# A change to a kernel

A Trainium2 kernel in raw Bass. Each change is traced through the code before it is run; then its result is given, and at the end why.

## The inputs

From the reference program:

~~~python
D_MODEL = 2048
BATCH = 1
SEQ = 256
DEPTH = 2
N_MIXERS = 2
GRID_W = 64
NORM_EPS = 1e-6
MLSTM_HEADS = 4
MLSTM_V_DIM = D_MODEL // MLSTM_HEADS
MLSTM_QK_DIM = MLSTM_V_DIM // 2
MLSTM_CHUNK = 128
MLSTM_F_BIAS_LO = 3.0
MLSTM_F_BIAS_HI = 6.0
MLSTM_IN = 2 * MLSTM_HEADS * MLSTM_QK_DIM + 2 * MLSTM_HEADS * MLSTM_V_DIM + 4 * MLSTM_HEADS
ATTN_HEAD_DIM = 128
ATTN_Q_HEADS = D_MODEL // ATTN_HEAD_DIM
ATTN_KV_HEADS = 4
ATTN_GROUPS = ATTN_Q_HEADS // ATTN_KV_HEADS
ATTN_Q_BLOCK = 128
ROPE_THETA = 10000.0
ATTN_IN = (ATTN_Q_HEADS + 2 * ATTN_KV_HEADS) * ATTN_HEAD_DIM
PEER_HEADS = 8
PEER_N_KEYS = 128
PEER_EXPERTS = PEER_N_KEYS ** 2
PEER_TOPK = 16
PEER_QUERY_DIM = 256
PEER_HALF = PEER_QUERY_DIM // 2
PEER_TOKEN_BLOCK = 128
PEER_V_SCALE = PEER_HEADS ** -0.5
kernel_name = "hybrid_mlstm_axialgqa_peer_encoder"
_drawn_inputs = setup_inputs
def setup_inputs(seed: int = 0) -> dict:
    key = jax.random.key(seed)
    ks = jax.random.split(key, 17)
    n_a = (DEPTH + N_MIXERS - 1) // N_MIXERS
    n_b = DEPTH // N_MIXERS
    f32 = jnp.float32
    nrm = lambda k, shape, scale: jax.random.normal(k, shape, f32) * scale
    gain = lambda k, shape: 1.0 + 0.05 * jax.random.normal(k, shape, f32)
    nq = ATTN_Q_HEADS * ATTN_HEAD_DIM
    f_bias = jnp.linspace(MLSTM_F_BIAS_LO, MLSTM_F_BIAS_HI, MLSTM_HEADS, dtype=f32)
    base = jnp.array([0.0, 1.0, 0.0, 1.0], f32)[:, None] * f_bias[None, :]
    return {
        'x': nrm(ks[0], (BATCH, SEQ, D_MODEL), 1.0),
        'ln_mix': gain(ks[1], (DEPTH, D_MODEL)),
        'ln_ffn': gain(ks[2], (DEPTH, D_MODEL)),
        'mlstm_w_in': nrm(ks[3], (n_a, D_MODEL, MLSTM_IN), D_MODEL ** -0.5),
        'mlstm_gate_bias': base[None] + nrm(ks[4], (n_a, 4, MLSTM_HEADS), 0.1),
        'mlstm_head_norm': gain(ks[5], (n_a, MLSTM_HEADS, MLSTM_V_DIM)),
        'mlstm_w_out': nrm(ks[6], (n_a, MLSTM_HEADS * MLSTM_V_DIM, D_MODEL), (MLSTM_HEADS * MLSTM_V_DIM) ** -0.5),
        'attn_w_in': nrm(ks[7], (n_b, D_MODEL, ATTN_IN), D_MODEL ** -0.5),
        'attn_q_norm': gain(ks[8], (n_b, ATTN_HEAD_DIM)),
        'attn_k_norm': gain(ks[9], (n_b, ATTN_HEAD_DIM)),
        'attn_w_out': nrm(ks[10], (n_b, nq, D_MODEL), nq ** -0.5),
        'peer_wq': nrm(ks[11], (DEPTH, D_MODEL, PEER_HEADS * PEER_QUERY_DIM), D_MODEL ** -0.5),
        'peer_k1': nrm(ks[12], (DEPTH, PEER_N_KEYS, PEER_HALF), PEER_HALF ** -0.5),
        'peer_k2': nrm(ks[13], (DEPTH, PEER_N_KEYS, PEER_HALF), PEER_HALF ** -0.5),
        'peer_u': nrm(ks[14], (DEPTH, PEER_EXPERTS, D_MODEL), D_MODEL ** -0.5),
        'peer_v': nrm(ks[15], (DEPTH, PEER_EXPERTS, D_MODEL), PEER_V_SCALE),
    }
def setup_inputs(seed=0):
    import zlib
    import numpy as np
    out = dict(_drawn_inputs(seed))
    spreads = {}
    factors = {'attn_q_norm': 4.857, 'attn_k_norm': 4.643}
    for name, (base, spread) in spreads.items():
        noise = np.random.default_rng([zlib.crc32(name.encode()), seed]).standard_normal(out[name].shape)
        drawn = base * np.exp(spread * noise) if base else spread * noise
        out[name] = __import__('jax').numpy.asarray(drawn.astype(out[name].dtype))
    for name, factor in factors.items():
        out[name] = (out[name] * factor).astype(out[name].dtype)
    return out
~~~

## The kernel

This version passes the check below. Parts that the changes do not touch are left out, as marked.

~~~python
import concourse.bass as bass
from concourse import mybir
from contextlib import ExitStack
import numpy as np
F32 = mybir.dt.float32
F32R = mybir.dt.float32r
U32 = mybir.dt.uint32
ALU = mybir.AluOpType
ACT = mybir.ActivationFunctionType
AX = mybir.AxisListType
P = 128
GRID_W = 64
# ... lines 13 to 64 left out
def trunk_kernel(nc, consts, x, ln_mix, ln_ffn, m_w_in, m_gate_bias, m_head_norm, m_w_out,
# ... lines 66 to 68 left out
    NB = x.shape[1] // P
# ... lines 70 to 78 left out
    CH = 512
    QK = KT // 4
    SLOT = QK * CH
    RING = 12
    NU = 10
    ND, NG = 3, 6
    DENSE = 1024
    UNITS = NB * HEADS
    assert SLOT == D and NB == 2 and T == 256 and M_V == CH and DH == P
    with ExitStack() as ctx:
# ... lines 89 to 103 left out
        arena = sb_placed("arena", 3 * NB * D + 2 * D)
# ... lines 105 to 133 left out
        banks = [ctx.enter_context(nc.psum_tensor(f"bank{i}", [P, CH], F32)) for i in range(8)]
        acc, trb, mis = banks[0:4], banks[4:6], banks[6:8]
# ... lines 136 to 168 left out
        vd_landed = [sem(f"vd_landed{s}") for s in range(ND)]
# ... lines 170 to 173 left out
        wb_full, wb_out = sem("wb_full"), sem("wb_out")
        vd_used, vg_added = sem("vd_used"), sem("vg_added")
        ahead_landed = [sem(f"ahead_landed{i}") for i in range(4)]
        diag_ready, ahead_used, ahead_added = sem("diag_ready"), sem("ahead_used"), sem("ahead_added")
        keys_landed = [sem(f"keys_landed{j}") for j in range(4)]
        bank_done = sem("bank_done")
        gates_ready = sem("gates_ready")
        x_out, stored = sem("x_out"), sem("stored")
        mproj = arena[:, 0:3 * NB * D].rearrange("p (b n) -> p b n", b=NB)
        m_v = mproj[:, :, 2 * NQK:2 * NQK + NV]
        m_o = mproj[:, :, 2 * NQK + NV:2 * NQK + 2 * NV]
        m_h = mproj[:, :, 0:NV]
        m_qkT = ring_sb[:, 10 * SLOT:12 * SLOT].rearrange("p (k t) -> p k t", t=T)
        def m_D(u):
            return mproj[:, u // 8, (u % 8) * T:(u % 8 + 1) * T]
        m_PT = ring[11].rearrange("p (h s t) -> p h s t", h=M_HEADS, s=NB)
        gate_rows = sb("gate_rows", 8 * 32)
        g_sb, gf, ge, gd, gr, gz, gz2, gp = (gate_rows[:, i * 32:(i + 1) * 32] for i in range(8))
        gls, ga, gB = sb("gls", 16), sb("ga", 16), sb("gB", 16)
        aT = keysT[0:8, 0:T]
        a_rows = nc.dram_tensor("a_rows", [8, T], F32, kind="Internal").ap()
        m_M, m_negM, m_nm, m_en, m_den, m_dn, m_rr = (sb(f"m_stat{i}", 16) for i in range(7))
        h_ssq, h_ms, h_r = sb("h_ssq", 8), sb("h_ms", 8), sb("h_r", 8)
        h_junk = ring[10][:, 0:CH]
        h_bank = [acc[0], acc[1], mis[0], mis[1]]
        H_ORDER = [(b, h) for b in range(NB) for h in range(M_HEADS - 1)] + [(b, M_HEADS - 1) for b in range(NB)]
        def h_count(g):
            return H_ORDER.index((g // 4, g % 4)) + 1
        a_k = arena[:, 0:1024].rearrange("p (b n) -> p b n", b=NB)
        a_v = arena[:, 1024:2048].rearrange("p (b n) -> p b n", b=NB)
        a_q = [arena[:, 2048 + i * 1024:3072 + i * 1024].rearrange("p (b n) -> p b n", b=NB) for i in range(2)]
        a_sq = arena[:, 4096:5120]
        a_t1 = arena[:, 5120:6144].rearrange("p (b h d) -> p b h d", b=NB, d=DH)
        a_t2 = arena[:, 6144:7168].rearrange("p (b h d) -> p b h d", b=NB, d=DH)
        a_qT = arena[:, 7168:11264].rearrange("p (k t) -> p k t", t=T)
        a_gcos, a_gsin = ([[shared[:, m * 512 + (2 * i + b) * P:m * 512 + (2 * i + b + 1) * P] for b in range(NB)]
                           for i in range(2)] for m in range(2))
        a_kT = ring[10][:, 0:A_KV * T].rearrange("p (k t) -> p k t", t=T)
        a_P = [ring[11][:, i * 512:(i + 1) * 512].rearrange("p (b s) -> p b s", b=NB) for i in range(2)]
        a_PT = [ring[11][:, 1024 + i * 512:1024 + (i + 1) * 512].rearrange("p (s t) -> p s t", s=NB) for i in range(2)]
        a_mx, a_nmx, a_sum, a_rs = (sb(f"a_stat{i}", 4) for i in range(4))
        q_ssq, q_ms, q_r = sb("q_ssq", 8), sb("q_ms", 8), sb("q_r", 40)
        def q_scale(n, b, h=None):
            at = 8 * n + 4 * b
            return q_r[:, at:at + 4] if h is None else q_r[:, at + h:at + h + 1]
        scores = actT_sb[:, :]
        scores_bh = scores.rearrange("p (b r) -> p b r", b=NB)
        wq_odd = [arena[:, (4 + i) * D:(5 + i) * D].rearrange("p (k n) -> p k n", n=2 * P) for i in range(2)]
        wq_even = [wq_more[:, i * D:(i + 1) * D].rearrange("p (k n) -> p k n", n=2 * P) for i in range(2)]
        taken = [0]
        def tile(cols, dt=F32):
            taken[0] += cols
            assert taken[0] <= M_ALL
            t = shared[:, taken[0] - cols:taken[0]]
            return t.bitcast(dt) if dt is not F32 else t
        q_T, onehot = tile(2 * 2 * P), tile(512)
        sq_junk = onehot
        scur, srep, cand, crep = tile(2 * P), tile(2 * P), tile(256), tile(256)
        t_val, t_idx, t_idf = tile(32), tile(32, U32), tile(32)
        c_top, c_pos, c_ab, sel_if = tile(16), tile(16, U32), tile(32, U32), tile(32)
        negmax, g_exp, g_sum, g_rec = tile(1), tile(16), tile(1), tile(1)
        gates = [tile(16), tile(16)]
        idx_first = sb("idx_first", 8, U32)
        idx_all = [sb(f"idx_all{b}", P, U32) for b in range(NB)]
        pair_all = [sb(f"pair_all{b}", 2 * P) for b in range(NB)]
        w_all = [gate_rows[:, b * P:(b + 1) * P] for b in range(NB)]
        dots = [tile(16), tile(16)]
        e_x2, e_t, e_th, e_p = (tile(16) for i in range(4))
        picks_T = q_T[:, 0:3 * P]
        LAYER_TILES = UNITS * TOPK
        PICKS = HEADS * TOPK
        assert PICKS == P
        rows_1 = actT_sb[:, 0:D]
        experts_W = [arena[:, 0:P * P], ring_sb[:, 0:P * P]]
        GROUP = 4
        GROUPS = P // GROUP
        spread = [gain[:, i * CH:(i + 1) * CH].rearrange("p (t e) -> p t e", e=P) for i in range(4)]
        spread += [rows_1[:, i * CH:(i + 1) * CH].rearrange("p (t e) -> p t e", e=P) for i in range(4)]
        onehot_2, weighted_1 = spread[0::2], spread[1::2]
        DEPTH = [2, 4]
        def wait_spread(eng, l, b, g):
            if g >= DEPTH[b]:
                eng.wait_ge(wb_full, (2 * l + b) * GROUPS + g - DEPTH[b] + 1)
            elif b or l:
                eng.wait_ge(wb_full, (2 * l + b) * GROUPS)
        d_slot = [ring[8 + i] for i in range(ND)]
        g_slot = ([actT_sb[:, D + i * DENSE:D + (i + 1) * DENSE] for i in range(2)]
                  + [ring[11][:, i * DENSE:(i + 1) * DENSE] for i in range(2)]
                  + [actT_sb[:, i * DENSE:(i + 1) * DENSE] for i in range(2)])
        N_AHEAD = 28
        ahead_slot = [ring[10 + i // 2][:, i % 2 * DENSE:(i % 2 + 1) * DENSE] for i in range(4)]
        AHEAD_AT = [(HEADS + 1 + v // 4) * TOPK + (0, 5, 8, 11)[v % 4] for v in range(N_AHEAD)]
        diag = [keysT[:, i * P:(i + 1) * P] for i in range(2)]
        G_ORDER = [(b, p + N_AHEAD * (1 - b)) for p in range(PICKS - N_AHEAD) for b in range(NB)]
        G_ORDER += [(1, p) for p in range(PICKS - N_AHEAD, PICKS)]
        G_ALL = len(G_ORDER)
        G_LAST = [max(j for j in range(G_ALL) if G_ORDER[j][0] == b) for b in range(NB)]
        G_SAME = [max([-1] + [i for i in range(j) if G_ORDER[i][0] == G_ORDER[j][0]]) for j in range(G_ALL)]
        G_SLOT = [j % NG for j in range(G_ALL)]
        G_USE = [G_SLOT[:j].count(G_SLOT[j]) for j in range(G_ALL)]
        G_BEFORE = [max([-1] + [i for i in range(j) if G_SLOT[i] == G_SLOT[j]]) for j in range(G_ALL)]
        def value_landed(l, j):
            return 16 * (l * G_SLOT.count(G_SLOT[j]) + G_USE[j] + 1)
        D_PAIRS = P // 2
        def uses(i, l, slots, per_layer):
            return l * sum(1 for t in range(per_layer) if t % slots == i % slots) + i // slots + 1
        FIRST_QUERY_SLOT = 5
        wq0_slot = [ring[2 * FIRST_QUERY_SLOT + i].rearrange("p (k n) -> p k n", n=2 * P) for i in range(2)]
        GR = {}
        n_groups = 0
        for name, n in (("n0", 8), ("qk", 8), ("a", 1), ("pt", M_HEADS), ("h", 8), ("n1", 8), ("t0", 2), ("n2", 8),
                        ("akT", 2), ("aqT", 6), ("apt_a", 8), ("aqT_last", 2), ("apt_b", A_HEADS - 8), ("n3", 8), ("t1", 2)):
            GR[name] = n_groups
            n_groups += n
        def apt(h):
            return GR["apt_a"] + h if h < 8 else GR["apt_b"] + h - 8
        def aqT(g):
            return GR["aqT"] + g if g < 6 else GR["aqT_last"] + g - 6
        def group_filled(pe, g):
            return tr_full[g % 2]
        def wait_bank(pe, g):
            if g >= 2:
                pe.wait_ge(tr_out[g % 2], g // 2)
        def wait_groups(eng, first, n):
            for par in range(2):
                last = max((g for g in range(first, first + n) if g % 2 == par), default=None)
                if last is not None:
                    eng.wait_ge(tr_out[par], last // 2 + 1)
        def copy_group(eng, copy, g, dst, cols=512, rows=P):
            eng.wait_ge(tr_full[g % 2], g // 2 + 1)
            src = trb[g % 2][0:rows, 0:cols]
            if len(dst.shape) == 3:
                src = src.rearrange("p (k t) -> p k t", t=dst.shape[2])
            copy(dst, src).then_inc(tr_out[g % 2], 1)
        FIRST_ROWS = [(0, 0), (0, 1), (1, 0), (1, 1), (0, 2), (1, 2), (0, 3), (1, 3)]
        def norm_dst(g, of, name=None):
            b, q = FIRST_ROWS[g] if name == "n0" else (g // 4, g % 4)
            return of[:, 4 * q:4 * q + 4, b * P:(b + 1) * P]
        def y_group(l, c, b):
            return GR[f"n{2 * l + 1}"] + 2 * c + b
        def copy_y(eng, copy, l, c, b):
            copy_group(eng, copy, y_group(l, c, b), yT[:, 4 * c:4 * c + 4, b * P:(b + 1) * P])
        assert all(y_group(l, 0, 0) % 2 for l in range(2))
# ... lines 317 to 373 left out
        def _(sp):
            sp.dma_start(xb[0][:, 0:CH], x[0, 0:P, 0:CH]).then_inc(x0_first_in, 16)
            def load_quarter(w, columns, dst, j, landed=w_landed):
                sp.dma_start(dst.rearrange("p (k n) -> p k n", n=CH),
                             w[j * CH:(j + 1) * CH, columns].rearrange("(k p) n -> p k n", p=P)).then_inc(landed[j], 16)
            def load_chunks(w, first, n, column=0, skip=0):
                with sp.Fori(skip, n) as c:
                    for j in range(4):
                        sp.wait_ge(w_used, c * 4 + (4 * first + j + 1))
                        load_quarter(w, bass.ds(c * CH + column * CH, CH), ring[2 * j], j)
# ... lines 384 to 402 left out
            def load_dense(l):
                for p in range(D_PAIRS):
# ... lines 405 to 407 left out
                    if p >= ND:
                        sp.wait_ge(vd_used, l * D_PAIRS + p - ND + 1)
                    sp.dma_start(d_slot[p % ND], vd_tab[l][p]).then_inc(vd_landed[p % ND], 16)
                    if l == 0 and p in KEYS_BEHIND:
                        j = KEYS_BEHIND.index(p)
                        sp.wait_ge(vd_used, 24 + 8 * j)
                        load_quarter(a_w_in[0], slice(4 * CH, 5 * CH), w_raw(16, j), j, keys_landed)
                        sp.sem_inc(w_landed[j], 16)
            KEYS_BEHIND = [28 + 8 * j for j in range(4)]
            load_quarter(m_w_in[0], slice(0, CH), ring[0], 0)
            sp.dma_start(xb[0][:, CH:D], x[0, 0:P, CH:D]).then_inc(x_in[0], 16)
            sp.dma_start(gain[:, CH:D], ln_mix[0, CH:D].partition_broadcast(P)).then_inc(gain_in, 16)
            load_quarter(m_w_in[0], slice(0, CH), ring[2], 1)
            sp.dma_start(xb[1], x[0, P:2 * P, :]).then_inc(x_in[1], 16)
            for j in range(2, 4):
                load_quarter(m_w_in[0], slice(0, CH), ring[2 * j], j)
# ... lines 424 to 430 left out
            sp.wait_ge(vd_used, D_PAIRS - 1)
            load_quarter(a_w_in[0], slice(5 * CH, 6 * CH), w_raw(17, 0), 0)
            sp.wait_ge(vg_added, G_ALL)
            load_quarter(a_w_in[0], slice(5 * CH, 6 * CH), w_raw(17, 1), 1)
            for j in range(2, 4):
                sp.wait_ge(w_used, 4 * 17 + j + 1)
                load_quarter(a_w_in[0], slice(5 * CH, 6 * CH), w_raw(17, j), j)
# ... lines 438 to 442 left out
            for b in range(NB):
                sp.wait_ge(vg_added, G_ALL + G_LAST[b] + 1)
                sp.dma_start(out[0, b * P:(b + 1) * P, DENSE:D], xb[b][:, DENSE:D]).then_inc(stored, 16)
            for b in range(NB):
                for n in range(2):
                    sp.wait_ge(x_out, 2 * NB + 2 * b + n + 1)
                    sp.dma_start(out[0, b * P:(b + 1) * P, n * CH:(n + 1) * CH],
                                 xb[b][:, n * CH:(n + 1) * CH]).then_inc(stored, 16)
            sp.wait_ge(stored, 16 * 6)
        @block.gpsimd
        def _(pool):
            pool_engine[0] = pool
            minus_half = const[:, C_POW:C_POW + 8]
            def first_rows():
                for b in range(NB):
                    for q in range(4):
# ... lines 459 to 466 left out
                        cols = slice(q * CH, (q + 1) * CH)
# ... lines 468 to 471 left out
            def norm(s, blocks=range(NB)):
                for b in blocks:
# ... lines 474 to 508 left out
            def values(l, j):
# ... lines 510 to 514 left out
                if j == 4:
                    pool.wait_ge(wb_full, (2 * l + 2) * GROUPS)
# ... lines 517 to 541 left out
        def _(act):
# ... lines 543 to 558 left out
            def square_part(l, c, b):
# ... lines 560 to 563 left out
                nc.scalar.activation(sq_junk, xb[b][:, c * CH:(c + 1) * CH], ACT.Square,
# ... lines 565 to 577 left out
            def project_chunk(dst, pair, par, func=ACT.Copy, split=split_ahead):
                c = pair * 2 + par
                split(c)
                for b in range(NB):
# ... lines 582 to 585 left out
                    nc.scalar.activation(dst[:, b, bass.ds(pair * (2 * CH) + par * CH, CH)],
                                         acc[2 * par + b][:, :], func, scale=rstd[:, b:b + 1]).then_inc(acc_out, 1)
            def project(dst, c0, c1, func=ACT.Copy):
                with act.Fori(c0 // 2, c1 // 2) as pair:
                    for par in range(2):
                        project_chunk(dst, pair, par, func)
            act.dma_start(gain[:, 0:CH], gains[0][0:CH].partition_broadcast(P)).then_inc(gain_first_in, 16)
# ... lines 593 to 660 left out
            act.wait_ge(w_used, 4 + 4 * 12)
            hi_groups(act, copy, "h", [0])
            project_chunk(mproj, 5, 1, ACT.Sigmoid, split=lambda c: None)
            hi_groups(act, copy, "h", [1])
            hi_weights(act, 12, [2])
            hi_groups(act, copy, "h", range(2, 4))
            hi_weights(act, 12, [3])
            hi_groups(act, copy, "h", range(4, 8))
            act.wait_ge(h_ready, 8)
            load_gain(2)
            hi_weights(act, 13, range(3))
            output_chunks(0, 12)
            def peer(l):
                def router_query(h, blocks=slice(0, NB)):
                    n = h + (l * (HEADS + 1) + 1) if blocks != slice(0, 1) else l * (HEADS + 1)
                    lo, hi = blocks.start, blocks.stop
                    act.wait_ge(rq_full, n + 1)
                    q_t = [t.rearrange("p (s t) -> p s t", s=2)[:, :, lo * P:hi * P] for t in (q_T[:, :], mis[0][:, :])]
                    nc.scalar.copy(*q_t).then_inc(rq_out, 1)
                def router_scores(h, blocks=slice(0, NB)):
                    n = h + (l * (HEADS + 1) + 1) if blocks != slice(0, 1) else l * (HEADS + 1)
                    lo, hi = blocks.start, blocks.stop
                    act.wait_ge(sc_full, n + 1)
                    act.wait_ge(rstd_ready, 2 * (2 * l + 1) + hi)
                    for b in range(lo, hi):
                        dst = scur[:, :] if (h, hi) == (0, 1) else scores_bh[:, b, h * (2 * P):(h + 1) * (2 * P)]
                        last = nc.scalar.activation(dst, mis[1][:, b * 2 * P:(b + 1) * 2 * P], ACT.Copy,
                                                    scale=rstd[:, b:b + 1])
                    last.then_inc(sc_out, 1)
                def gate_exp(gu):
                    act.wait_ge(top_ready, gu + 1)
                    nc.scalar.activation(g_exp[:, :], c_top[:, :], ACT.Exp, bias=negmax[:, :],
                                         accum_out=g_sum[:, :]).then_inc(gexp_ready, 1)
                def picks_copied(b):
                    if b:
                        act.wait_ge(wb_full, (2 * l + 1) * GROUPS)
                    copy_group(act, copy, GR[f"t{l}"] + b, picks_T[:, :], cols=3 * P)
                def onehot_group(b, g):
                    wait_spread(act, l, b, g)
                    if g < 2:
                        at = GR[f"t{l}"] + b
                        act.wait_ge(tr_out[at % 2], at // 2 + 1)
                    if b == 0:
                        both = gain[:, 2 * (g % 2) * CH:2 * (g % 2 + 1) * CH]
                        for j in range(2 * GROUP):
                            t = (P if j < GROUP else 0) + GROUP * g + j % GROUP
                            st.did(nc.scalar.activation(both[:, j * P:(j + 1) * P], numbers, ACT.Abs,
                                                        bias=picks_T[:, t:t + 1], scale=-1.0))
                        st.need(st.n)
                        st.need(st.did(nc.scalar.activation(both, both, ACT.Relu, bias=1.0, scale=-1.0)))
                        for j in range(GROUP):
                            t = 2 * P + GROUP * g + j
                            last = nc.scalar.activation(weighted_1[g % 2][:, j, :], weighted_1[g % 2][:, j, :], ACT.Copy,
                                                        scale=picks_T[:, t:t + 1])
                            if j < GROUP - 1:
                                st.did(last)
                        last.then_inc(onehot_act, 1)
                        return
                    rows = onehot_2[g % DEPTH[b]]
                    for j in range(GROUP):
                        t = GROUP * g + j
                        st.did(nc.scalar.activation(rows[:, j, :], numbers, ACT.Abs,
                                                    bias=picks_T[:, P + t:P + t + 1], scale=-1.0))
                    st.need(st.n)
                    nc.scalar.activation(rows, rows, ACT.Relu, bias=1.0,
# ... lines 726 to 733 stand in the diff
                    else:
                        act.wait_ge(weight_done, l * UNITS + HEADS)
                    nc.scalar.activation(diag[v % 2], ident, ACT.Copy,
                                         scale=w_all[0][:, v:v + 1]).then_inc(diag_ready, 1)
                def polynomial(gu):
                    d = dots[gu % 2][:, :]
                    act.wait_ge(dot_done, (gu + 1) * TOPK)
                    if gu:
                        act.wait_ge(weight_done, gu)
                    st.need(st.did(nc.scalar.activation(e_x2[:, :], d, ACT.Square)))
                    nc.scalar.activation(e_t[:, :], e_x2[:, :], ACT.Identity, bias=gelu_c,
                                         scale=GELU_C * GELU_A).then_inc(poly_ready, 1)
                def tangent(gu):
                    act.wait_ge(arg_ready, gu + 1)
                    nc.scalar.activation(e_th[:, :], e_t[:, :], ACT.Tanh).then_inc(tanh_ready, 1)
                GROUPS_AT = [(HEADS, k) for k in (9, 11, 13)]
                GROUPS_AT += [(u, k) for u in range(HEADS + 1, UNITS) for k in (2, 8, 10, 12)] + [(UNITS - 1, 14)]
                assert len(GROUPS_AT) == GROUPS
                def unit(u):
                    gu = l * UNITS + u
                    head, (query_copy_at, _, scores_copy_at) = scored_head(u), scored_at(u)
                    for k in range(TOPK):
                        if k == 1 and u:
                            polynomial(gu - 1)
                        if k == 4 and u:
                            tangent(gu - 1)
                        if k == choice_at(u)[1] + 1 and u < UNITS - 1:
                            gate_exp(gu + 1)
                        if (u, k) == (HEADS, 8):
                            picks_copied(0)
                        if (u, k) == (0, 0):
                            router_scores(0, slice(1, 2))
                        if head is not None and k == query_copy_at:
                            router_query(head)
                        if head is not None and k == scores_copy_at:
                            router_scores(head)
                        if (u, k) in GROUPS_AT:
                            g = GROUPS_AT.index((u, k))
                            if 3 <= g < 3 + N_AHEAD:
                                diagonal(g - 3)
                            onehot_group(0, g)
                            if g:
                                weights_group(0, g - 1)
                base = l * UNITS
                square_part(l, 3, 0)
                router_query(0, slice(0, 1))
                router_scores(0, slice(0, 1))
                copy_y(act, copy, l, 2, 1)
                gate_exp(base)
                square_part(l, 3, 1)
                copy_y(act, copy, l, 3, 1)
                router_query(0, slice(1, 2))
                for u in range(UNITS):
                    unit(u)
                weights_group(0, GROUPS - 1)
                polynomial((l + 1) * UNITS - 1)
                tangent((l + 1) * UNITS - 1)
                picks_copied(1)
                onehot_group(1, 1)
                onehot_group(1, 3)
                for g in range(GROUPS):
                    weights_group(1, g)
                    if g % 2 and g + 4 < GROUPS:
                        onehot_group(1, g + 4)
            peer(0)
# ... lines 799 to 806 left out
            def square_heads(c, n):
                if n:
                    act.wait_ge(msq_ready, n)
                for b in range(NB):
# ... lines 811 to 814 left out
                    nc.scalar.activation(a_sq[:, b * CH:(b + 1) * CH], acc[2 * (c % 2) + b][:, :],
# ... lines 816 to 829 left out
            for b in range(NB):
                nc.scalar.copy(a_v[:, b, :], acc[2 + b][:, :]).then_inc(acc_out, 1)
# ... lines 832 to 834 left out
            def exponents(h):
# ... lines 836 to 838 left out
                for b in range(NB):
                    nc.scalar.activation(a_P[h % 2][:, b, :], mis[h % 2][:, b * T:(b + 1) * T], ACT.Exp,
# ... lines 841 to 866 left out
            for h in range(2, A_HEADS + 2):
# ... lines 868 to 872 left out
                nc.scalar.copy(actT_hi[:, h - 2, :], acc[(h - 2) % 4][:, 0:T]).then_inc(o_hi, 1)
# ... lines 874 to 881 left out
        def _(pe):
            mm, tp = nc.tensor.matmul, nc.tensor.transpose
# ... lines 884 to 902 left out
            def project(first, end, within=None, after=None, opening=None):
                rows_lo = attn_lo if first == 16 else actT_lo
                def quarter(c, par, b, j, between=None):
# ... lines 906 to 909 left out
                    for k in range(QK):
                        x_hi, x_lo = (t[:, QK * j + k, b * P:(b + 1) * P] for t in (actT_hi, rows_lo))
                        w_hi_k, w_lo_k = (t[j][:, k * CH:(k + 1) * CH] for t in (w_hi_of, w_lo_of))
                        for i, (xp, wp) in enumerate(((x_hi, w_hi_k), (x_hi, w_lo_k), (x_lo, w_hi_k))):
                            last = mm(acc[2 * par + b][:, :], xp, wp, start=(j == 0 and k == 0 and i == 0),
                                      stop=(j == 3 and k == QK - 1 and i == 2), skip_group_check=True)
# ... lines 916 to 947 left out
            def router(l, h, parts):
                slots, landed = (wq_odd, wq_odd_landed) if h % 2 else (wq_even, wq_even_landed)
                loads = l * (HEADS // 2) + (h + 1) // 2 if h % 2 else l * (HEADS // 2 - 1) + h // 2
                for side, half in parts:
                    if side == 0:
                        pe.wait_ge(landed[half], 16 * loads)
                    for k in range(8 * half, 8 * half + 8):
                        last = mm(mis[0][:, side * T:(side + 1) * T], slots[half][:, k % 8, side * P:(side + 1) * P],
                                  yT[:, k, :], start=(k == 0), stop=(k == KT - 1), skip_group_check=True)
                if parts[-1] == ROUTER_PARTS[-1]:
                    last.then_inc(rq_full, 1)
            def first_router(l, b, chunks):
# ... lines 960 to 962 left out
                for side in range(2):
                    for k in range(4 * chunks[0], 4 * chunks[-1] + 4):
                        last = mm(mis[0][:, side * T + b * P:side * T + (b + 1) * P],
                                  wq0_slot[k // 8][:, k % 8, side * P:(side + 1) * P], yT[:, k, b * P:(b + 1) * P],
                                  start=(side == 0 and k == 0), stop=(k == KT - 1), skip_group_check=True)
# ... lines 968 to 977 left out
            def router_scores(l, h, blocks=(0, 1)):
                n = h + (l * (HEADS + 1) + 1) if blocks != (0,) else l * (HEADS + 1)
                pe.wait_ge(rq_out, n + 1)
                for b in blocks:
                    for side in range(2):
                        i = 2 * b + side
                        last = mm(mis[1][:, i * P:(i + 1) * P], q_T[:, (2 * side + b) * P:(2 * side + b + 1) * P],
                                  keysT[:, side * P:(side + 1) * P], start=True, stop=True, skip_group_check=True)
# ... lines 986 to 1018 left out
            for k in range(KT):
                parts = ((w_gate_hi, actT_hi), (w_gate_lo, actT_hi), (w_gate_hi, actT_lo))
                for i, (wp, xp) in enumerate(parts):
                    last = mm(mis[0][0:16, 0:T], wp[:, k * 16:(k + 1) * 16], xp[:, k, :],
# ... lines 1023 to 1025 left out
            for b in range(NB):
                last = tp(mis[1][:, b * 16:(b + 1) * 16], gatesT[:, b * P:(b + 1) * P], const[0:16, C_ID:C_ID + 16])
# ... lines 1028 to 1031 left out
            for b in range(NB):
                for d in range(2):
                    o = mis[1][:, b * 8 + d * 4:b * 8 + d * 4 + 4]
                    both = b == (1 if d == 0 else 0)
                    last = mm(o, tri[d], gls[:, b * 8 + d * 4:b * 8 + d * 4 + 4], start=True, stop=not both)
                    if both:
                        last = mm(o, ones, gls[:, (1 - b) * 8 + d * 4:(1 - b) * 8 + d * 4 + 4], start=False, stop=True)
# ... lines 1039 to 1060 left out
            for i in range(8):
# ... lines 1062 to 1064 left out
                for d in range(M_QK // P):
                    last = mm(mis[i % 2][:, 0:T], m_qkT[:, 2 * head + d, b * P:(b + 1) * P],
# ... lines 1067 to 1072 left out
            def heads_between(c, j):
# ... lines 1074 to 1083 left out
                    last.then_inc(tr_full[(GR["pt"] + h) % 2], 1)
                pe.wait_ge(acc_out, 4 + 22)
                wait_groups(pe, GR["pt"], M_HEADS)
                for i in range(8):
                    b, head = i // 4, i % 4
                    if i >= 4:
                        pe.wait_ge(h_out, i - 3)
                        pe.wait_ge(act_done, i - 3)
                    for s in range(NB):
                        last = mm(h_bank[i % 4][:, :], m_PT[:, head, s, b * P:(b + 1) * P],
                                  m_v[:, s, head * M_V:(head + 1) * M_V], start=(s == 0), stop=(s == NB - 1))
                    last.then_inc(h_full, 1)
            project(8, 12, after=heads_between)
            def output_opening(quarter):
                pe.wait_ge(h_out, 8)
                pe.wait_ge(act_done, 8)
                wait_groups(pe, GR["h"], 1)
                quarter(0, 0)
                gated(0, [2, 3])
                wait_groups(pe, GR["h"] + 1, 1)
                quarter(0, 1)
                gated(1, range(2))
                wait_groups(pe, GR["h"] + 2, 1)
                quarter(0, 2)
                gated(1, [2])
                wait_groups(pe, GR["h"] + 4, 1)
                quarter(1, 0)
                gated(1, [3])
                wait_groups(pe, GR["h"] + 5, 1)
                quarter(1, 1)
                wait_groups(pe, GR["h"] + 3, 1)
                quarter(0, 3)
                for j in (2, 3):
                    wait_groups(pe, GR["h"] + 4 + j, 1)
                    quarter(1, j)
            project(12, 16, opening=output_opening, within=last_chunk(0), after=y_behind(0, 12))
            def peer(l):
                def picks_transposed(b):
                    at = GR[f"t{l}"] + b
                    pe.wait_ge(weight_done, l * UNITS + (b + 1) * HEADS)
                    wait_bank(pe, at)
                    for i, src in enumerate((pair_all[b][:, 0:P], pair_all[b][:, P:2 * P], w_all[b][:, :])):
                        last = tp(trb[at % 2][:, i * P:(i + 1) * P], src, ident)
                    last.then_inc(tr_full[at % 2], 1)
                def weights_group(b, g):
                    done = (2 * l + b) * GROUPS + g
                    if b == 0:
                        pe.wait_ge(onehot_act, l * (GROUPS + GROUPS // 2) + g + 1)
                    elif g % 2:
                        pe.wait_ge(onehot_act, l * (GROUPS + GROUPS // 2) + GROUPS + g // 2 + 1)
                    else:
                        pe.wait_ge(onehot_dve, l * (GROUPS // 2) + g // 2 + 1)
                    if b:
                        pe.wait_ge(weighted_ready, l * GROUPS + g + 1)
                    if done >= 2:
                        pe.wait_ge(wb_out, done - 1)
                    for j in range(GROUP):
                        last = mm(mis[g % 2][:, j * P:(j + 1) * P], onehot_2[g % DEPTH[b]][:, j, :],
                                  weighted_1[g % DEPTH[b]][:, j, :],
                                  start=True, stop=True, skip_group_check=True)
                    last.then_inc(wb_full, 1)
                def value_ahead(v):
                    pe.wait_ge(ahead_landed[v % 4], 16 * uses(v, l, 4, N_AHEAD))
                    pe.wait_ge(diag_ready, l * N_AHEAD + v + 1)
                    for n in range(2):
# ... lines 1149 to 1168 stand in the diff
                    for k in range(TOPK):
                        routed = k in queries_at(u)
                        scored = scored_head(u) is not None and k == scored_at(u)[1]
                        if (routed or scored) and (u, k) > (0, 0):
                            pe.wait_ge(dot_done, gu * TOPK + k)
                        if routed:
                            head, part = queries_at(u)[k]
                            router(l, head, parts=[ROUTER_PARTS[part]])
                        if scored:
                            router_scores(l, scored_head(u))
                first_router(l, 1, (0, 1, 2))
                y_transposes(l, 3, 1)
                first_router(l, 1, (3,))
                router_scores(l, 0, (1,))
                for u in range(HEADS):
                    unit(u)
                picks_transposed(0)
                pe.wait_ge(sc_out, (l + 1) * (HEADS + 1))
                pe.wait_ge(acc_out, 4 + 2 * (M_CHUNKS if l == 0 else ALL_CHUNKS))
                for g in range(GROUPS):
                    weights_group(0, g)
# ... lines 1190 to 1197 stand in the diff
                wait_bank(pe, at)
                for i in range(4):
                    head, b = i // 2, i % 2
                    last = tp(trb[at % 2][:, i * P:(i + 1) * P], src[:, b, head * P:(head + 1) * P], ident)
                last.then_inc(tr_full[at % 2], 1)
            def transposed_queries(c):
                pe.wait_ge(qk_ready, 2 * (c + 2))
                for g in range(2):
                    transposed_heads(aqT(2 * c + g), a_q[c % 2][:, :, 2 * g * P:(2 * g + 2) * P])
            def a_scores(h):
                if h >= 2:
                    pe.wait_ge(ap_ready, 2 * (h - 1))
                for b in range(NB):
                    last = mm(mis[h % 2][:, b * T:(b + 1) * T], a_qT[:, h, b * P:(b + 1) * P],
                              a_kT[:, h // (A_HEADS // A_KV), :], start=True, stop=True, skip_group_check=True)
                last.then_inc(as_full, 1)
            def a_transposed(h):
                g = apt(h)
                pe.wait_ge(an_ready, 2 * h + 2)
                wait_bank(pe, g)
                for i in range(4):
                    s, b = i // 2, i % 2
                    last = tp(trb[g % 2][:, i * P:(i + 1) * P], a_P[h % 2][:, b, s * P:(s + 1) * P], ident)
                last.then_inc(tr_full[g % 2], 1)
            def a_values(h):
                wait_groups(pe, apt(h), 1)
                if h >= 4:
                    pe.wait_ge(o_out, h - 3)
                elif h >= 2:
                    pe.wait_ge(acc_out, 4 + 2 * 21 + h - 1)
                kv = h // (A_HEADS // A_KV)
                for s in range(NB):
                    last = mm(acc[h % 4][:, 0:T], a_v[:, s, kv * P:(kv + 1) * P],
                              a_PT[h % 2][:, s, :], start=(s == 0), stop=(s == NB - 1))
                last.then_inc(o_full, 1)
            def last_queries(g):
                pe.wait_ge(qk_ready, 2 * (3 + 2))
                transposed_heads(aqT(6 + g), a_q[1][:, :, 2 * g * P:(2 * g + 2) * P])
            def between(c, j):
                if c == 17 and j == 2:
                    pe.wait_ge(qk_ready, 2)
                    for g in range(2):
                        transposed_heads(GR["akT"] + g, a_k[:, :, 2 * g * P:(2 * g + 2) * P])
                if c in (19, 20) and j == 2:
                    transposed_queries(c - 19)
                if (c, j) == (20, 3):
                    wait_groups(pe, GR["akT"], 4)
                    a_scores(0)
                    a_scores(1)
                if (c, j) == (21, 1):
                    transposed_queries(2)
                if (c, j) == (21, 2):
                    a_transposed(0)
                    a_transposed(1)
                    a_scores(2)
                    a_scores(3)
                if (c, j) == (21, 3):
                    pe.wait_ge(acc_out, 4 + 2 * 21)
                    a_values(0)
            def keys_first(quarter):
                def first_half(k):
                    if k == 1:
                        pe.wait_ge(n2_half_ready, 1)
                        for g in (4, 5):
                            transposed_group("n2", xn[1], g)
# ... lines 1263 to 1316 left out
        def _(dve):
# ... lines 1318 to 1430 left out
            def add_output(first, l, split=None):
                stage, gain_no = 2 * l + 1, 2 * l + 2
                def add_part(c, b):
# ... lines 1434 to 1437 left out
                    cols = slice(c * CH, (c + 1) * CH)
                    v.tensor_tensor(xb[b][:, cols], acc[2 * (c % 2) + b][:, :], xb[b][:, cols], ALU.add).then_inc(acc_out, 1)
# ... lines 1440 to 1484 left out
            copy(gatesT[:, :], mis[0][0:16, 0:T]).then_inc(gT_ready, 1)
            dve.wait_ge(gates_full, 1)
            dve.wait_ge(rstd_ready, 2)
            for b in range(NB):
                n = did(v.scalar_tensor_tensor(out=g_sb[:, b * 16:(b + 1) * 16], in0=mis[1][:, b * 16:(b + 1) * 16],
# ... lines 1490 to 1514 left out
            did(v.tensor_copy(gB[:, :], mis[1][:, 0:16]))
            v.tensor_tensor(w4(ga), g_i, w4(mis[1]), ALU.subtract).then_inc(a_ready, 1)
# ... lines 1517 to 1548 left out
            for i in range(8):
                head, b = i // 2, i % 2
                dve.wait_ge(s_full, i + 1)
                for d in range(2):
                    k = (d * M_HEADS + head) * 2 + b
                    dve.wait_ge(decay_ready, k + 1)
                    v.tensor_tensor_reduce(m_D(k), mis[i % 2][:, 0:T], m_D(k), M_QK ** -0.5, 0.0,
# ... lines 1556 to 1625 left out
            def peer(l):
                added = [0]
                rows = [xn[0], rows_1]
                def weighted_group(g):
                    b = 1
                    wait_spread(dve, l, b, g)
                    for j in range(GROUP):
                        t = GROUP * g + j
# ... lines 1634 to 1636 left out
                    if g % 2 == 0:
                        v.tensor_tensor(onehot_2[g % DEPTH[b]], numbers.unsqueeze(1).to_broadcast([P, GROUP, P]),
                                        picks_T[:, P + GROUP * g:P + GROUP * (g + 1)].unsqueeze(2).to_broadcast([P, GROUP, P]),
                                        ALU.is_equal).then_inc(onehot_dve, 1)
                def add_value():
# ... lines 1642 to 1645 left out
                    if j == 0:
                        dve.wait_ge(ahead_added, 2 * (l + 1))
# ... lines 1648 to 1651 left out
                    v.scalar_tensor_tensor(out=xb[b][:, DENSE:D], in0=g_slot[G_SLOT[j]], scalar=w_all[b][:, p:p + 1],
                                           in1=xb[b][:, DENSE:D], op0=ALU.mult, op1=ALU.add).then_inc(vg_added, 1)
# ... lines 1654 to 1666 left out
                def unit(u):
                    gu, b, more = l * UNITS + u, u // HEADS, u < UNITS - 1
                    def expert(k):
                        i = u * TOPK + k
                        dve.wait_ge(u_landed[i % NU], 16 * uses(i, l, NU, LAYER_TILES))
# ... lines 1672 to 1695 left out
                for n in range(2):
                    cols = slice(DENSE + n * CH, DENSE + (n + 1) * CH)
                    v.tensor_tensor(xb[0][:, cols], acc[n][:, :], xb[0][:, cols], ALU.add).then_inc(ahead_added, 1)
                weights((l + 1) * UNITS - 1)
                wait_groups(dve, GR[f"t{l}"] + 1, 1)
                for g in range(GROUPS):
# ... lines 1702 to 1706 left out
                for b in range(NB):
                    for n in range(2):
                        if (b, n) != (1, 1):
                            dve.wait_ge(bank_done, 3 * l + 2 * b + n + 1)
                        else:
                            dve.wait_ge(vd_used, (l + 1) * D_PAIRS)
                        cols = slice(n * CH, (n + 1) * CH)
                        v.tensor_tensor(xb[b][:, cols], acc[2 * b + n][:, :], xb[b][:, cols], ALU.add).then_inc(x_out, 1)
# ... lines 1715 to 1738 left out
            HC = CH // DH
# ... lines 1740 to 1745 left out
            def rotate_products(c, n, b, i):
                dve.wait_ge(sq_ready, 2 * n + b + 1)
                x4 = acc[2 * (c % 2) + b][:, :].rearrange("p (h d) -> p h d", d=DH)
# ... lines 1749 to 1757 left out
            def rotate_sums(c, at, dst, is_key):
                for b in range(NB):
                    need(at[b])
                    dve.wait_ge(acc_out, 4 + 2 * c + b + 1)
                    out = dst[:, b, :].rearrange("p (h d) -> p h d", d=DH)
# ... lines 1763 to 1766 left out
            def rotate(c, n, dst, is_key):
# ... lines 1768 to 1770 left out
                rotate_sums(c, at, dst, is_key)
                if is_key:
                    dve.wait_ge(rq_ready, n + 1)
                    need(st.n)
                    for b in range(NB):
                        v.tensor_tensor(dst[:, b, :].rearrange("p (h d) -> p h d", d=DH), a_t1[:, b],
# ... lines 1777 to 1794 left out
            def maxima(h):
                c = slice(2 * (h % 2), 2 * (h % 2) + 2)
                dve.wait_ge(as_full, h + 1)
                need(did(v.tensor_reduce(a_mx[:, c], mis[h % 2][:, :].rearrange("p (b s) -> p b s", b=NB),
# ... lines 1799 to 1804 left out
            def output_lo(h):
                dve.wait_ge(o_hi, h + 1)
                v.tensor_tensor(actT_lo[:, h, :], acc[h % 4][:, 0:T], actT_hi[:, h, :].bitcast(F32),
# ... lines 1808 to 1899 left out
~~~

## The check

Each version is built for the chip and then run in the instruction-level simulator with its race detector on. The run must end, and the outputs must be finite and agree with the reference within bounds. A version can fail by a data race, a semaphore race, a deadlock, NaN or inf, wrong values, a read of memory that it has not written, or a refusal by the build. The simulator fills memory that was never written with NaN and refuses most reads of bytes that still belong to an earlier tile.

## Change 1, to the kernel above

~~~diff
--- before.py
+++ after.py
@@ -726,8 +726,8 @@
                                          scale=-1.0).then_inc(onehot_act, 1)
                 def weights_group(b, g):
                     act.wait_ge(wb_full, (2 * l + b) * GROUPS + g + 1)
-                    dst = experts_W[b].rearrange("p (i t) -> p t i", t=P)[:, GROUP * g:GROUP * (g + 1), :]
-                    copy(dst, mis[g % 2][:, :].rearrange("p (t i) -> p t i", i=P)).then_inc(wb_out, 1)
+                    dst = experts_W[b][:, GROUP * g * P:GROUP * (g + 1) * P]
+                    copy(dst, mis[g % 2][:, :]).then_inc(wb_out, 1)
                 def diagonal(v):
                     if v >= 2:
                         act.wait_ge(ahead_used, l * N_AHEAD + v - 1)
@@ -1149,20 +1149,22 @@
                         last = mm(acc[n][:, :], diag[v % 2], ahead_slot[v % 4][:, n * CH:(n + 1) * CH],
                                   start=(v == 0), stop=(v == N_AHEAD - 1), skip_group_check=True)
                     last.then_inc(ahead_used, 1)
+                def dense_blocks(p, i, blocks):
+                    pe.wait_ge(vd_landed[p % ND], 16 * uses(p, l, ND, D_PAIRS))
+                    e = 2 * p + i
+                    for b in blocks:
+                        for n in range(2):
+                            last = mm(acc[2 * b + n][:, :], experts_W[b].rearrange("p (t i) -> p i t", i=P)[:, e, :],
+                                      d_slot[p % ND][:, i * DENSE + n * CH:i * DENSE + (n + 1) * CH],
+                                      start=(e == 0), stop=(e == P - 1), skip_group_check=True)
+                            if e == P - 1 and (b, n) != (1, 1):
+                                last.then_inc(bank_done, 1)
+                    return last
                 def dense():
-                    pe.wait_ge(ahead_added, 2 * (l + 1))
                     pe.wait_ge(wb_out, (2 * l + 2) * GROUPS)
                     for p in range(D_PAIRS):
-                        pe.wait_ge(vd_landed[p % ND], 16 * uses(p, l, ND, D_PAIRS))
                         for i in range(2):
-                            e = 2 * p + i
-                            for b in range(NB):
-                                for n in range(2):
-                                    last = mm(acc[2 * b + n][:, :], experts_W[b][:, e * P:(e + 1) * P],
-                                              d_slot[p % ND][:, i * DENSE + n * CH:i * DENSE + (n + 1) * CH],
-                                              start=(e == 0), stop=(e == P - 1), skip_group_check=True)
-                                    if e == P - 1 and (b, n) != (1, 1):
-                                        last.then_inc(bank_done, 1)
+                            last = dense_blocks(p, i, range(NB) if p >= ND else [1])
                         last.then_inc(vd_used, 1)
                 def unit(u):
                     gu = l * UNITS + u
@@ -1190,8 +1192,13 @@
                     if 3 <= g < 3 + N_AHEAD:
                         value_ahead(g - 3)
                 picks_transposed(1)
+                pe.wait_ge(ahead_added, 2 * (l + 1))
+                pe.wait_ge(wb_out, (2 * l + 1) * GROUPS)
                 for g in range(GROUPS):
                     weights_group(1, g)
+                    early, odd = divmod(g - 7, 4)
+                    if 0 <= early < 2 * ND and not odd:
+                        dense_blocks(early // 2, early % 2, [0])
                 dense()
             peer(0)
             def transposed_heads(at, src):
~~~

### Trace

1. The diff, hunk by hunk.
 - ACT `weights_group`: the destination in `experts_W[b]` goes from a view with column i*128+t to the contiguous columns 512g..512g+511. The source is bank `mis[g % 2]`; the semaphores are `wb_full` and `wb_out`.
 - PE `dense_blocks(p, i, blocks)` is new. It waits `vd_landed`, reads `experts_W[b]` through `"p (t i) -> p i t"` and `d_slot[p % ND]`, writes `acc[2 * b + n]` and increments `bank_done`.
 - PE `dense`: the `ahead_added` wait leaves. For p < 3 only b = 1 is computed. `vd_used` is still incremented once per p.
 - PE, loop over `weights_group(1, g)`: waits on `ahead_added` and `wb_out` come before it, and early b = 0 blocks run inside it.

2. Values under the new layout. The bank holds column (t, i) of group g at j*128+i, with t = 4g+j. The plain copy puts it at 512g+128j+i = t*128+i. The reader takes i = e, so column t*128+e for t = 0..127. The old pair stored it at e*128+t and read e*128..e*128+127. Both give [P, 128] with the same numbers. The later dimension steps 128 elements inside one partition's row of 16384 columns, last index 127*128+127 = 16383, so it stays in bounds. The stationary operand is legal: dim 0 still gives the partitions. The values are right if the bytes survive.

3. Early blocks: `early, odd = divmod(g - 7, 4)`. g = 0 gives early = -2, so none. g = 7, 11, 15, 19, 23, 27 give early 0..5, so (p, i) = (0,0), (0,1), (1,0), (1,1), (2,0), (2,1), e = 0..5. g = 31 gives early = 6, which `early < 2 * ND` excludes. In `dense`, b = 0 resumes at p = 3, e = 6. Every e is covered once for both blocks. `start=(e == 0)` comes first on banks acc[0] and acc[1], and the matmuls interleaved with them go to `mis`, which are other banks. By the Trainium skill's PSUM page a `first_mm` clears only its own bank, so the sums stay intact.

4. Are acc[0] and acc[1] free at g = 7? They held the `value_ahead` sums. DVE reads them in `v.tensor_tensor(xb[0][:, cols], acc[n][:, :], ...)` with `ahead_added`, and PE now waits `2 * (l + 1)` before the loop. Could this deadlock? DVE makes those two increments before `weights((l + 1) * UNITS - 1)`, and `picks_transposed(1)` already needs that last `weight_done`. No cycle.

5. Is `experts_W[0]` complete? The new wait `wb_out >= (2 * l + 1) * GROUPS` is 32 for l = 0, and ACT calls `weights_group(0, GROUPS - 1)` before `picks_copied(1)`. It is met without any `weights_group(1, g)` work. For b = 1, `dense` keeps `(2 * l + 2) * GROUPS`. Closed.

6. Slots and `vd_used`. The early blocks read d_slot 0..2 after `vd_landed` reaches 16 in layer 0. SP refills slot 0 at p = 3 only after `vd_used >= 1`, and that increment is on the last b = 1 matmul of p = 0, issued after the early blocks. The skill's TensorE page has matmuls complete in program order, so the refill is behind both. The lines at the head of `load_dense`'s loop are left out, so any further gate on p = 0..2 is not visible. `bank_done` still gets three increments at e = 127 in the order (0,0), (0,1), (1,0).

7. Do first writes into the arena and ring now come too early? `experts_W[0]` is arena columns 0..16383. `experts_W[1]` is ring columns 0..16383, which is slots 0..7 at SLOT = 2048. In the old form group 0 already touched every 128-column row of the whole buffer, so earlier users of every slot had to be finished then. The new group 0 touches only columns 0..511 behind the same waits. No new hazard at the front end.

8. The release end. Who overwrites these buffers while `dense` runs? In layer 0 SP does, with `if l == 0 and p in KEYS_BEHIND`: `sp.wait_ge(vd_used, 24 + 8 * j)`, then `load_quarter(a_w_in[0], ..., w_raw(16, j), j, keys_landed)`. The body of `w_raw` is left out. What does the count release?
 - j = 0: 24 pairs, e = 0..47 done. Old columns 0..6143 of each `experts_W[b]` are dead, which is slots 0..2.
 - j = 1: 32 pairs, 64 experts, columns 0..8191, slots 0..3.
 - j = 2: 40 pairs, columns 0..10239, slots 0..4.
 - j = 3: 48 pairs, columns 0..12287, slots 0..5.
 Each extra 8 pairs frees exactly 16*128 = 2048 columns, one SLOT, the size of one quarter load.

9. Could the wait protect something else? The d slots turn over every 3 pairs and are refilled by the same loop up to p = 63, so a count of 24 frees none of them. `w_raw(17, 0)` waits `D_PAIRS - 1` and `w_raw(17, 1)` waits `vg_added`, which fits a dense slot and the value slots in ring[11]. At 24, 32, 40 and 48 the only things PE retires in such a progression are columns of `experts_W`. The destination of the key quarters is thus a slot inside one of those two buffers, inferred from the counts since the definition is left out.

10. Under the new layout, what is dead at `vd_used = 24`? Each block reads t*128+e for every t, so e = 48 reads columns 48, 176, ..., 16304. All eight slots of both buffers are still read for e = 48..127. A slot such as columns 4096..6143 holds t = 32..47 for all i, and PE reads it in every remaining block up to e = 127.
 With j = 0, p = 28: SP has passed `vd_used >= 26` for its own refill, passes 24, and starts a 2048-column DMA into a slot. PE still has pairs 26 or 28 through 63 to run, and no wait orders those reads before the DMA's writes. `keys_landed` is not waited on in `dense`, and the DMA waits for no later `vd_used`. The write and the strided reads are unordered. j = 1, 2, 3 repeat this with 32, 24 and 16 pairs still outstanding.

11. The remaining consequence is that sums for e >= 48 would mix raw key weights into the expert weights, giving finite wrong values. The race detector meets the unordered access first, as the DMA and the strided reads overlap in layer 0.

12. Weighing. The early blocks, the banks, `vd_used`, `bank_done` and the index algebra all close. The fault is the transposed storage: progress through e no longer frees contiguous columns, while SP's key loads in `KEYS_BEHIND` still rely on it. It depends on the unseen `w_raw`, but the 2048-column pitch of the waits points to slots in these buffers. The forecast is a data race between SP's DMA for `w_raw(16, 0)` and PE's stationary reads of `experts_W` in layer 0.

Verdict before the run: it fails with a data race (chance of passing: 10 in 100).

### Result

The version failed with a data race.

~~~text
RaceCondition: Single-core race (core 0)
READ(arena) without proper synchronization with prior op WRITE(arena) that updates keys_landed0 to 16, but this READ only waited on keys_landed0 >= 0. The prior op is SDMA packets on HWDGE queue of SP (qSPDynamicHW) engines 0,1,2,3,4,5,6,7,8,9,10,11,12,13,14,15 (#117 on engine 0).
Prior Instruction I-231 :  SP DMACopy wait:S[vd_used]>=24 out=[dt.float32@arena_set+4096:[[16384, 128], [512, 4], [1, 512]]] in=[dt.float32@in_attn_w_in_dram_set+2048:[[3072, 128], [393216, 4], [1, 512]]] queue=qSPDynamicHW mode=Copy oob_is_err=True cce_op=AluOpType.bypass single_packet=False ant_dge_precooked=True  update:S[keys_landed0]+=16
Current Instruction I-10575 :  PE Matmult wait:S[vd_landed2]>=144 out=[dt.float32@bank0_set:[[512, 128], [1, 512]]] in=[dt.float32@ring_sb_set+20480:[[24576, 128], [1, 512]], dt.float32@arena_set+52:[[16384, 128], [128, 128]]] start_tensor_calc=False stop_tensor_calc=False tile_size=(128, 128) tile_position=(0, 0) 
~~~

## Trying a fix

Steps 8 to 10 found it: SP's `load_quarter` into `w_raw(16, 0)` writes arena+4096 after `vd_used` >= 24, while PE's I-10575 (arena+52, step 128, so e = 52, pair 26) still strides over every slot. The repair tried here holds all four key loads until `vd_used` reaches `D_PAIRS`, outside the loop that feeds those pairs.

~~~diff
--- before.py
+++ after.py
@@ -409,7 +409,7 @@
                         sp.wait_ge(vd_used, l * D_PAIRS + p - ND + 1)
                     sp.dma_start(d_slot[p % ND], vd_tab[l][p]).then_inc(vd_landed[p % ND], 16)
-                    if l == 0 and p in KEYS_BEHIND:
-                        j = KEYS_BEHIND.index(p)
-                        sp.wait_ge(vd_used, 24 + 8 * j)
+                if l == 0:
+                    sp.wait_ge(vd_used, D_PAIRS)
+                    for j in range(4):
                         load_quarter(a_w_in[0], slice(4 * CH, 5 * CH), w_raw(16, j), j, keys_landed)
                         sp.sem_inc(w_landed[j], 16)
~~~

The last `vd_used` increment follows every strided read, so the key writes, and any work that waits for `keys_landed`, come after them. All 64 dense loads are issued before SP waits for 64, and no printed wait on the way to `dense` needs the keys, so no cycle shows. The order of `w_landed` increments stays. A left-out writer into these buffers gated by another partial count is the remaining risk, likely a small one. Chance of passing: 87 in 100.

The patched version passed the check.

The run confirms that the four key loads after `vd_used` >= `D_PAIRS` pass the simulator; the patched version was not run on a chip. The patch cures the fault and keeps the plain copy and the early blocks. It gives up the overlap of the key loads with the dense blocks. That the loads for j = 1..3 also need the later wait is inferred, since the body of `w_raw` is left out. In printed lines `KEYS_BEHIND` is now unused, and the wait for `D_PAIRS - 1` before `w_raw(17, 0)` adds nothing.

## Why change 1 failed

A part of a buffer may be refilled at a progress count only if every read of the bytes it holds is finished at that count or is otherwise ordered before the refill. The rule comes from the code's release counts. Before the change, block e read only columns e*128 to e*128+127, so each finished pair freed contiguous columns. A chip could be harmed: the Trainium skill's DMA page leaves ordering to semaphores, and key weights could be read as expert weights (not run).

The trace in hindsight. The forecast was right, and by the real cause. Step 10 decided it, with step 8's table of dead columns. Step 9 inferred the destination from the counts because `w_raw` is left out; the message settles it for j = 0 as arena+4096. The slots of j = 1..3 stay unprinted.

Step 10 is false in "with 32, 24 and 16 pairs still outstanding": the refill waits at p = 36, 44, 52 already demand 34, 42, 50, leaving at most 30, 22, 14. Step 11 is false in "sums for e >= 48": the refill wait of 26 finishes e = 0..51 first, so damage starts at e = 52 at the earliest.

The early blocks of steps 3 to 6 remain in the patched version, which settles them for the simulator.

To carry over. When a change transposes how a buffer is stored, check every writer that reuses parts of it on a progress count: every read of the old bytes in the part released at each count must be finished by then, or be otherwise ordered before the new write.
